# Gated linear-attention and token-mixing block with convolutional feed-forward for 2048 tokens

A Trainium2 kernel in raw Bass, and a series of changes to it. Each change is traced through the code, then its result is given.

The kernel walks four tiles of 512 tokens, and for each tile runs four heads, a gated mix, an output projection, a convolutional feed-forward and a down projection. Weights stream as units: the sync engine loads `raw`, the scalar engine makes `w_hi`, the gpsimd engine makes the remainder `w_lo`, and the tensor engine multiplies both parts into PSUM. The scalar and vector engines empty the banks, apply the activations and norms, and build the next operands in SBUF, where the temporaries share the ten slots of `pool`. Order between engines comes from semaphores alone: `evac` counts drained banks, `unit_done` counts finished weight units, and each `Steps` object turns a named step and a turn into a threshold on its own semaphore.

## The inputs

The reference program's inputs, by name, type and shape:

~~~text
x: float32 [1, 2048, 1024]
mix_norm: float32 [1, 1024]
w_in: float32 [1, 1024, 5120]
gm_ln_g: float32 [1, 512]
gm_ln_b: float32 [1, 512]
gm_ws: float32 [1, 4, 128, 128]
gm_bs: float32 [1, 4, 128]
hg_lb_logits: float32 [1, 512]
hg_norm_g: float32 [1, 128]
w_br_gm: float32 [1, 512, 1024]
w_br_hg: float32 [1, 512, 1024]
w_out: float32 [1, 1024, 1024]
ffn_norm: float32 [1, 1024]
w_up: float32 [1, 1024, 5632]
conv_w: float32 [1, 3, 5632]
conv_b: float32 [1, 5632]
w_down: float32 [1, 2816, 1024]
final_norm: float32 [1024]
~~~

## The kernel

This version passes the check below.

~~~python
import concourse.bass as bass
from concourse import mybir
F32 = mybir.dt.float32
F32R = mybir.dt.float32r
U32 = mybir.dt.uint32
ACT = mybir.ActivationFunctionType
ALU = mybir.AluOpType
P = 128
D = 1024
SEQ = 2048
TT = 512
NT = SEQ // TT
NC = TT // P
KD = D // P
NH = 4
FF = 2816
KF = FF // P
EPS = 1e-6
TINY = 1e-30
LB_MAX = 0.999
LEVELS = [1, 2, 4, 8, 16, 32, 64]
GM_CHUNK = 64
GM_BANKS = (2, 3, 5, 7)
U_FRONT = 0
U_MIX = U_FRONT + 6 * NH
U_OUT = U_MIX + 3 * KD
U_UP = U_OUT + KD
U_DOWN = U_UP + 2 * KF
UNITS = U_DOWN + 3 * KD
DOWN_SPLIT = [0, 8, 15, KF]
B_MIX = 3 * NH
B_OUT = B_MIX + KD
B_UP = B_OUT + KD // 2
B_DOWN = B_UP + KF
B_TILE = B_DOWN + KD // 2
C_MIXN, C_FFNN, C_FINN = 0, KD, 2 * KD
C_LB = 3 * KD
C_LNG = C_LB + NH
C_HGN = C_LNG + NH
C_CW = C_HGN + 1
C_CB = C_CW + 3 * 2 * KF
N_PAR = C_CB + 2 * KF
class Steps:
    def __init__(self, sem, names):
        self.sem, self.names, self.n = sem, names, 0
    def did(self, name):
        assert self.names[self.n % len(self.names)] == name, (self.names[self.n % len(self.names)], name)
        self.n += 1
        return self.sem, 1
    def at(self, name, turn):
        return self.sem, turn * len(self.names) + self.names.index(name) + 1
    def before(self, turn):
        return self.sem, turn * len(self.names)
def halves(ap, s):
    v = ap.rearrange("p (n two s) -> p n two s", two=2, s=s)
    return v[:, :, 0, :], v[:, :, 1, :]
def blocks(ap, s):
    return ap.rearrange("p (n s) -> p n s", s=s)
def spread(ap, s):
    return ap.unsqueeze(2).broadcast_to([P, ap.shape[1], s])
def build(nc, x_t, w_units, par, masks_in, ident_in, gm_wt, ln_b, gm_bs, out):
    top = [nc.sbuf_base + (-nc.sbuf_base) % 64]
    def place(name, shape, dt=F32, at=None):
        size = 4
        for n in shape[1:]:
            size *= n
        if at is None:
            at = top[0]
            top[0] += size + (-size) % 64
            assert top[0] <= nc.sbuf_usable_end, (name, top[0])
        return nc.alloc_sbuf_tensor_at(name, shape, dt, offset=at)
    def room(size):
        at = top[0]
        top[0] += size
        return at
    BLK = TT * 4
    raw = [place(f"raw{i}", [P, KD, P]) for i in range(2)]
    w_hi = [place(f"w_hi{i}", [P, KD, P], F32R) for i in range(2)]
    w_lo = [place(f"w_lo{i}", [P, KD, P], F32R) for i in range(2)]
    h_hi = place("h_hi", [P, KD, TT], F32R)
    at_lo = room(KD * BLK)
    h_lo = place("h_lo", [P, KD, TT], F32R, at_lo)
    x_in = place("x_in", [P, KD, TT], F32, at_lo)
    res = place("res", [P, KD, TT])
    carry = place("carry", [P, NH, P])
    state = place("state", [P, NC, P])
    halo = place("halo", [P, (NT + 1) * 2 * KF, 2])
    params = place("params", [P, N_PAR])
    lower = place("lower", [P, 4, NH])
    masks = place("masks", [P, NC * P + len(LEVELS) * NC * P // 2], U32)
    ident = place("ident", [P, P])
    ones = place("ones", [P, P])
    eps = place("eps", [P, 1])
    scratch = place("scratch", [P, 8])
    gm_w = place("gm_w", [P, NH, P])
    gm_b = place("gm_b", [P, NH, P])
    stats = place("stats", [P, NC, 6])
    moments = place("moments", [P, NC, 2])
    spreads = place("spreads", [P, 2, NC])
    arena = room(2 * KF * BLK)
    g_hi = place("g_hi", [P, KF, TT], F32R, arena)
    g_lo = place("g_lo", [P, KF, TT], F32R, arena + KF * BLK)
    a_hi = place("a_hi", [P, NH, TT], F32R, arena)
    a_lo = place("a_lo", [P, NH, TT], F32R, arena + 4 * BLK)
    b_hi = place("b_hi", [P, NH, TT], F32R, arena + 8 * BLK)
    b_lo = place("b_lo", [P, NH, TT], F32R, arena + 12 * BLK)
    y_at = arena + 16 * BLK
    y_hi = place("y_hi", [P, KD, TT], F32R, y_at)
    y_lo = place("y_lo", [P, KD, TT], F32R, y_at + KD * BLK)
    q0 = place("q0", [P, TT], F32, y_at)
    qp = place("qp", [P, TT], F32, y_at + BLK)
    kp = {s: place(f"kp{s}", [P, TT], F32, y_at + (2 + n) * BLK)
          for n, s in enumerate(LEVELS + [P])}
    q_right = {s: place(f"qr{s}", [P, TT // 2], F32, y_at + 10 * BLK + n * BLK // 2)
               for n, s in enumerate(LEVELS)}
    t_at = y_at + 14 * BLK
    total = {}
    for s in LEVELS + [P]:
        total[s] = place(f"total{s}", [P, TT // s], F32, t_at)
        t_at += TT // s * 4
    assert t_at <= y_at + 16 * BLK
    u_act = place("u_act", [P, NH, TT], F32, y_at + 16 * BLK)
    v_tok = place("v_tok", [P, NC, NH * P], F32, y_at + 20 * BLK)
    late = y_at + 24 * BLK
    og_act = place("og_act", [P, TT], F32, late)
    i_tok = place("i_tok", [P, TT], F32, late + BLK)
    k_tok = place("k_tok", [P, TT], F32, late + 2 * BLK)
    scores = place("scores", [P, TT], F32, late + 3 * BLK)
    assert late + 4 * BLK <= arena + 2 * KF * BLK
    SLOT = BLK + 64
    pool = room(10 * SLOT)
    def temp(name, slot, width=TT):
        return place(name, [P, width], F32, pool + slot * SLOT)
    sig_f, sig_nf, sig_q, sig_og = (temp(n, i) for i, n in enumerate(("sig_f", "sig_nf", "sig_q", "sig_og")))
    i_raw, v_act, o_sq, o_rms = temp("i_raw", 4), temp("v_act", 5), temp("o_sq", 6), temp("o_rms", 7)
    o_unit, b_f32 = temp("o_unit", 8), temp("b_f32", 9)
    sq_n, sum_n, rms_n, inv_n = temp("sq_n", 0), temp("sum_n", 1), temp("rms_n", 2), temp("inv_n", 3)
    h_f32 = [temp("h_f32a", 4), temp("h_f32b", 5)]
    sq_r, rms_r, inv_r, sum_r = temp("sq_r", 6), temp("rms_r", 7), temp("inv_r", 8), temp("sum_r", 9)
    conv = [temp("conv0", 0), temp("conv1", 1)]
    silu, g_f32 = temp("silu", 2), temp("g_f32", 3)
    z = [temp("z0", 4, TT + 2), temp("z1", 5, TT + 2)]
    gate_a, gate_b = [temp("ga0", 0), temp("ga1", 1)], [temp("gb0", 2), temp("gb1", 3)]
    gm_mix, a_f32 = temp("gm_mix", 8), temp("a_f32", 9)
    br_b, br_a, y_f32 = temp("br_b", 4), temp("br_a", 5), temp("y_f32", 6)
    lnb_row, bs_row = temp("lnb_row", 0), temp("bs_row", 1)
    bank = [nc.alloc_psum_tensor(f"bank{i}", [P, TT], F32) for i in range(8)]
    def sem(name):
        return nc.alloc_semaphore(name)
    consts_in, x_next_in, res_in, out_sent = sem("consts_in"), sem("x_next_in"), sem("res_in"), sem("out_sent")
    raw_in = [sem("raw_in0"), sem("raw_in1")]
    hi_made, lo_made, unit_done = sem("hi_made"), sem("lo_made"), sem("unit_done")
    evac = [sem("evac0"), sem("evac1")]
    N_CONST = 16 * 6
    head_act = Steps(sem("head_act"), ["sig_f", "sig_q", "sig_og", "i_tok", "k_tok", "v_tok", "o_sq", "o_rms"])
    head_pe = Steps(sem("head_pe"), ["i_tok", "s1", "diag", "k_tok", "s64_32", "s16_8", "s4_2", "v_tok", "update",
                                     "o", "o_sum"])
    names = ["forget", "floor", "qp1"]
    for s in LEVELS:
        names += [f"qr{s}", f"qp{2 * s}", f"kl{2 * s}", f"kr{2 * s}", f"t{2 * s}"]
    head_dve = Steps(sem("head_dve"), ["k"] + names + ["m1", "m0", "m64", "m32", "m16", "m8", "m4", "m2", "st0", "st1",
                                                       "st2", "st3", "st4", "inv", "unit", "b", "b_hi", "b_lo"])
    gm_dve = Steps(sem("gm_dve"), [f"bn{c}" for c in range(NC)] + [f"ag{c}" for c in range(NC)] + ["inv"]
                   + [f"vn{c}" for c in range(NC)]
                   + [f"{n}{h}" for h in range(NH) for n in ("mix", "a", "a_hi", "a_lo")])
    gm_act = Steps(sem("gm_act"), ["std"])
    gm_pe = Steps(sem("gm_pe"), [f"mix{h}" for h in range(NH)])
    mix_dve = Steps(sem("mix_dve"), [f"{n}{j}" for j in range(2) for n in ("b", "a", "y", "y_hi", "y_lo")])
    res_act = Steps(sem("res_act"), ["sq"])
    res_dve = Steps(sem("res_dve"), ["sum"])
    zero_dve = Steps(sem("zero_dve"), ["scores", "sum_out", "sum_down", "sum_n"])
    norm_pe = Steps(sem("norm_pe"), ["ssq"])
    norm_act = Steps(sem("norm_act"), ["rms"] + [f"hi{c}" for c in range(KD)])
    pre_act = Steps(sem("pre_act"), ["sq"])
    pre_dve = Steps(sem("pre_dve"), ["sum"])
    names = ["inv"]
    for a in range(0, KD, 4):
        names.append(f"f{a}")
        for c in range(a, a + 4):
            names += ([f"f{c + 1}"] if c + 1 < a + 4 else []) + [f"lo{c}"]
    norm_dve = Steps(sem("norm_dve"), names)
    up_act = Steps(sem("up_act"), ["silu"])
    up_dve = Steps(sem("up_dve"), ["c0", "d0", "e0", "c1", "d1", "e1", "g", "g_hi", "g_lo"])
    fin_pe, fin_act = Steps(sem("fin_pe"), ["ssq"]), Steps(sem("fin_act"), ["rms"])
    fin_dve = Steps(sem("fin_dve"), ["inv"] + [f"o{c}" for c in range(KD)])
    pro_dve, pro_act, pro_pe = sem("pro_dve"), sem("pro_act"), sem("pro_pe")
    def par_col(c, n=1):
        return params[:, c:c + n]
    def par_dyn(c, i):
        return params[:, bass.ds(c + i, 1)]
    mask_of, at = {0: masks[:, 0:TT]}, TT
    for s in LEVELS:
        mask_of[s] = masks[:, at:at + TT // 2]
        at += TT // 2
    level_place = {1: (3, 0), 64: (5, 0), 32: (5, 1), 16: (6, 0), 8: (6, 1), 4: (7, 0), 2: (7, 1)}
    def level_out(s):
        b, half = level_place[s]
        return bank[b][:, half * TT // 2:(half + 1) * TT // 2]
    block = nc.Block()
    block.__enter__()
    @block.sync
    def _(sp):
        def load(unit, slot):
            sp.dma_start(raw[slot][:, :, :], w_units[unit]).then_inc(raw_in[slot], 16)
        def stream(t, first, last):
            with sp.Fori(0, (last - first) // 2) as i:
                for j in range(2):
                    sp.wait_ge(lo_made, t * UNITS + i * 2 + (first + j + 1))
                    load(i * 2 + (first + j + 2), j)
        for a, b in ((params[:, :], par), (masks[:, :], masks_in), (ident[:, :], ident_in), (gm_w[:, :, :], gm_wt),
                     (lnb_row[:, :], ln_b.broadcast_to([P, NH * P])), (bs_row[:, :], gm_bs.broadcast_to([P, NH * P]))):
            sp.dma_start(a, b).then_inc(consts_in, 16)
        sp.dma_start(x_in[:, :, :], x_t[0]).then_inc(x_next_in, 16)
        load(0, 0)
        load(1, 1)
        with sp.Fori(0, NT) as t:
            stream(t, 0, 12)
            sp.wait_ge(*fin_dve.before(t))
            sp.wait_ge(pro_dve, 1)
            sp.dma_start(out[t], res[:, :, :]).then_inc(out_sent, 16)
            stream(t, 12, 24)
            sp.wait_ge(out_sent, t * 16 + 16)
            sp.dma_start(res[:, :, :], x_t[t]).then_inc(res_in, 16)
            stream(t, 24, U_DOWN + 4)
            sp.wait_ge(unit_done, t * UNITS + U_DOWN)
            sp.dma_start(x_in[:, :, :], x_t[t + 1]).then_inc(x_next_in, 16)
            stream(t, U_DOWN + 4, UNITS)
        sp.wait_ge(*fin_dve.before(NT))
        sp.dma_start(out[NT], res[:, :, :]).then_inc(out_sent, 16)
        sp.wait_ge(out_sent, 16 * (NT + 1))
    @block.gpsimd
    def _(po):
        with po.Fori(0, (NT * UNITS + 2) // 2) as i:
            for j in range(2):
                po.wait_ge(hi_made, i * 2 + (j + 1))
                po.tensor_tensor(w_lo[j][:, :, :], raw[j][:, :, :], w_hi[j][:, :, :].bitcast(F32),
                                 ALU.subtract).then_inc(lo_made, 1)
    @block.scalar
    def _(act):
        def weights_hi(t, u, i=0):
            slot = u % 2
            act.wait_ge(unit_done, t * UNITS + i + (u + 1))
            act.wait_ge(raw_in[slot], t * (8 * UNITS) + i * 8 + 16 * (u // 2 + 2))
            act.activation(w_hi[slot][:, :, :], raw[slot][:, :, :], ACT.Copy).then_inc(hi_made, 1)
        def pre_square(turn, c):
            act.wait_ge(x_next_in, turn * 16 + 16)
            act.wait_ge(*pre_dve.before(turn * KD + c))
            act.activation(sq_n[:, :], x_in[:, c, :], ACT.Square).then_inc(*pre_act.did("sq"))
        def norm_rms(turn):
            act.wait_ge(*norm_pe.at("ssq", turn))
            act.activation(rms_n[:, :], bank[2][:, :], ACT.Sqrt, bias=eps[:, 0:1],
                           scale=1.0 / D).then_inc(*norm_act.did("rms"))
        def norm_hi(turn, a, b):
            for c in range(a, b):
                act.wait_ge(*norm_dve.at(f"f{c}", turn))
                act.activation(h_hi[:, c, :], h_f32[c % 2][:, :], ACT.Copy).then_inc(*norm_act.did(f"hi{c}"))
        for j in range(2):
            act.wait_ge(raw_in[j], 16)
            act.activation(w_hi[j][:, :, :], raw[j][:, :, :], ACT.Copy).then_inc(hi_made, 1)
        act.wait_ge(pro_dve, 2)
        act.activation(lower[:, 1, :], lower[:, 0, :], ACT.Exp).then_inc(pro_act, 1)
        act.wait_ge(pro_pe, 1)
        for c in range(KD):
            pre_square(0, c)
        norm_rms(0)
        norm_hi(0, 0, KD)
        with act.Fori(0, NT) as t:
            with act.Fori(0, NH) as h:
                it = t * NH + h
                u = h * 6
                weights_hi(t, 0, u)
                act.activation(sig_f[:, :], bank[0][:, :], ACT.Sigmoid).then_inc(*head_act.did("sig_f"))
                act.activation(sig_nf[:, :], bank[0][:, :], ACT.Sigmoid, scale=-1.0).then_inc(evac[0], 1)
                weights_hi(t, 1, u)
                act.activation(sig_q[:, :], bank[1][:, :], ACT.Sigmoid).then_inc(*head_act.did("sig_q"))
                weights_hi(t, 2, u)
                act.activation(i_raw[:, :], bank[0][:, :], ACT.Copy).then_inc(evac[0], 1)
                weights_hi(t, 3, u)
                act.activation(sig_og[:, :], bank[1][:, :], ACT.Sigmoid).then_inc(*head_act.did("sig_og"))
                act.wait_ge(*head_pe.at("i_tok", it))
                act.activation(i_tok[:, :], bank[2][:, :], ACT.Copy).then_inc(*head_act.did("i_tok"))
                weights_hi(t, 4, u)
                act.activation(v_act[:, :], bank[0][:, :], ACT.Gelu).then_inc(evac[0], 1)
                act.wait_ge(*head_pe.at("k_tok", it))
                act.activation(k_tok[:, :], bank[2][:, :], ACT.Copy).then_inc(*head_act.did("k_tok"))
                weights_hi(t, 5, u)
                act.activation(u_act[:, h, :], bank[1][:, :], ACT.Gelu).then_inc(evac[1], 1)
                act.wait_ge(*head_pe.at("v_tok", it))
                act.activation(v_tok[:, :, bass.ts(h, P)], blocks(bank[3][:, :], P),
                               ACT.Copy).then_inc(*head_act.did("v_tok"))
                act.wait_ge(*head_pe.at("o", it))
                act.activation(o_sq[:, :], bank[4][:, :], ACT.Square).then_inc(*head_act.did("o_sq"))
                act.wait_ge(*head_pe.at("o_sum", it))
                act.activation(o_rms[:, :], bank[5][:, :], ACT.Sqrt, bias=eps[:, 0:1],
                               scale=1.0 / P).then_inc(*head_act.did("o_rms"))
            act.wait_ge(*gm_dve.at(f"ag{NC - 1}", t))
            act.activation(spreads[:, 0, :], moments[:, :, 1], ACT.Sqrt, bias=eps[:, 0:1]).then_inc(*gm_act.did("std"))
            def mix_pair(t, it, u):
                act.wait_ge(*mix_dve.before(it))
                for j in range(2):
                    weights_hi(t, U_MIX + 2 * j, u)
                    act.activation(gate_a[j][:, :], bank[0][:, :], ACT.Sigmoid).then_inc(evac[0], 1)
                    weights_hi(t, U_MIX + 2 * j + 1, u)
                    act.activation(gate_b[j][:, :], bank[1][:, :], ACT.Sigmoid).then_inc(evac[1], 1)
                for j in range(2):
                    weights_hi(t, U_MIX + 4 + j, u)
            with act.Fori(0, KD // 2) as p:
                mix_pair(t, t * (KD // 2) + p, p * 6)
            with act.Fori(0, KD // 2) as p:
                for j in range(2):
                    weights_hi(t, U_OUT + j, p * 2)
                    act.wait_ge(evac[j], t * B_TILE + p + (B_OUT + 1))
                    act.wait_ge(*res_dve.before(t * (2 * KD) + p * 2 + j))
                    act.activation(sq_r[:, :], res[:, p * 2 + j, :],
                                   ACT.Square).then_inc(*res_act.did("sq"))
            norm_rms(t * 2 + 1)
            norm_hi(t * 2 + 1, 0, KD)
            with act.Fori(0, KF) as f:
                it = t * KF + f
                act.wait_ge(*up_dve.before(it))
                for j in range(2):
                    weights_hi(t, U_UP + j, f * 2)
                    col = t * (2 * KF) + f + j * KF
                    act.activation(z[j][:, 0:2], halo[:, col, :], ACT.Copy)
                    act.activation(halo[:, col + 2 * KF, :], bank[j][:, TT - 2:TT], ACT.Copy)
                    act.activation(z[j][:, 2:TT + 2], bank[j][:, :], ACT.Copy).then_inc(evac[j], 1)
                act.wait_ge(*up_dve.at("e0", it))
                act.activation(silu[:, :], conv[0][:, :], ACT.Silu).then_inc(*up_act.did("silu"))
            for p in range(KD // 2):
                for j in range(2):
                    for part in range(3):
                        weights_hi(t, U_DOWN + 6 * p + 3 * j + part)
                        if p == 1 and part < 2:
                            for c in range(4 * j + 2 * part, 4 * j + 2 * part + 2):
                                pre_square(t + 1, c)
                        if p == 2 and j == 0 and part == 0:
                            norm_rms(t * 2 + 2)
                        if p >= 2 and j == 0 and part < 2:
                            norm_hi(t * 2 + 2, 4 * (p - 2) + 2 * part, 4 * (p - 2) + 2 * part + 2)
                    c = 2 * p + j
                    act.wait_ge(evac[j], t * B_TILE + (B_DOWN + p + 1))
                    act.wait_ge(*res_dve.before(t * (2 * KD) + KD + c))
                    act.activation(sq_r[:, :], res[:, c, :], ACT.Square).then_inc(*res_act.did("sq"))
            act.wait_ge(*fin_pe.at("ssq", t))
            act.activation(rms_r[:, :], bank[3][:, :], ACT.Sqrt, bias=eps[:, 0:1],
                           scale=1.0 / D).then_inc(*fin_act.did("rms"))
    @block.vector
    def _(dve):
        def pre_sum(turn, c):
            dve.wait_ge(*pre_act.at("sq", turn * KD + c))
            dve.tensor_tensor(sum_n[:, :], sum_n[:, :], sq_n[:, :], ALU.add).then_inc(*pre_dve.did("sum"))
        def norm_inv(turn):
            dve.wait_ge(*norm_act.at("rms", turn))
            dve.reciprocal(inv_n[:, :], rms_n[:, :]).then_inc(*norm_dve.did("inv"))
        def norm_parts(turn, src, col, a, b):
            def whole(c):
                dve.wait_ge(*norm_dve.at(f"lo{c - 2}" if c > 1 else "inv", turn))
                dve.scalar_tensor_tensor(out=h_f32[c % 2][:, :], in0=src[:, c, :], scalar=par_col(col + c),
                                         in1=inv_n[:, :], op0=ALU.mult, op1=ALU.mult).then_inc(*norm_dve.did(f"f{c}"))
            whole(a)
            for c in range(a, b):
                if c + 1 < b:
                    whole(c + 1)
                dve.wait_ge(*norm_act.at(f"hi{c}", turn))
                dve.tensor_tensor(h_lo[:, c, :], h_f32[c % 2][:, :], h_hi[:, c, :].bitcast(F32),
                                  ALU.subtract).then_inc(*norm_dve.did(f"lo{c}"))
        dve.memset(res[:, :, :], 0.0).then_inc(pro_dve, 1)
        dve.memset(carry[:, :, :], 0.0)
        dve.memset(halo[:, 0:2 * KF, :], 0.0)
        dve.memset(ones[:, :], 1.0)
        dve.memset(eps[:, :], EPS)
        dve.wait_ge(consts_in, N_CONST)
        dve.memset(gm_w[GM_CHUNK:P, :, 0:GM_CHUNK], 0.0)
        lb = par_col(C_LB, NH)
        dve.tensor_tensor(lower[:, 0, :], lb, lb, ALU.subtract).then_inc(pro_dve, 1)
        dve.wait_ge(pro_act, 1)
        dve.reciprocal(lower[:, 2, :], lower[:, 1, :]).then_inc(pro_dve, 1)
        dve.wait_ge(pro_dve, 3)
        dve.tensor_tensor(lower[:, 3, :], lower[:, 1, :], lower[:, 2, :], ALU.mult).then_inc(pro_dve, 1)
        dve.wait_ge(pro_dve, 4)
        dve.tensor_tensor(lower[:, 1, :], lower[:, 3, :], lower[:, 3, :], ALU.subtract).then_inc(pro_dve, 1)
        dve.wait_ge(pro_dve, 5)
        dve.tensor_scalar(lower[:, 2, :], lower[:, 1, :], 0.0, LB_MAX, ALU.max, ALU.min).then_inc(pro_dve, 1)
        dve.wait_ge(pro_dve, 6)
        dve.tensor_scalar(lower[:, 3, :], lower[:, 2, :], -1.0, 1.0, ALU.mult, ALU.add).then_inc(pro_dve, 1)
        dve.wait_ge(pro_pe, 1)
        dve.tensor_tensor(gm_b[:, :, :], blocks(bank[3][:, :], P), blocks(bs_row[:, :], P), ALU.add).then_inc(pro_dve, 1)
        dve.wait_ge(pro_dve, 8)
        dve.memset(sum_n[:, :], 0.0).then_inc(pro_dve, 1)
        dve.wait_ge(pro_dve, 9)
        for c in range(KD):
            pre_sum(0, c)
        norm_inv(0)
        norm_parts(0, x_in, C_MIXN, 0, KD // 2)
        norm_parts(0, x_in, C_MIXN, KD // 2, KD)
        with dve.Fori(0, NT) as t:
            dve.memset(scores[:, :], 0.0).then_inc(*zero_dve.did("scores"))
            with dve.Fori(0, NH) as h:
                it = t * NH + h
                used = t * B_TILE + h * 3
                keep = lower[:, 3, bass.ds(h, 1)]
                def then(name):
                    dve.wait_ge(*head_dve.at(name, it))
                dve.wait_ge(evac[0], used + 1)
                dve.tensor_scalar(kp[1][:, :], sig_nf[:, :], keep, None, ALU.mult).then_inc(*head_dve.did("k"))
                dve.wait_ge(*head_act.at("sig_f", it))
                dve.tensor_scalar(total[1][:, :], sig_f[:, :], keep, lower[:, 2, bass.ds(h, 1)], ALU.mult,
                                  ALU.add).then_inc(*head_dve.did("forget"))
                then("forget")
                dve.tensor_scalar(total[1][:, :], total[1][:, :], TINY, None, ALU.max).then_inc(*head_dve.did("floor"))
                dve.wait_ge(*head_act.at("sig_q", it))
                dve.tensor_tensor(q0[:, :], sig_q[:, :], bank[1][:, :], ALU.mult).then_inc(evac[1], 1)
                then("floor")
                dve.wait_ge(evac[1], used + 1)
                dve.tensor_tensor(qp[:, :], q0[:, :], total[1][:, :], ALU.mult).then_inc(*head_dve.did("qp1"))
                for s in LEVELS:
                    then(f"t{s}" if s > 1 else "qp1")
                    q_l, q_r = halves(qp[:, :], s)
                    k_l, k_r = halves(kp[s][:, :], s)
                    k2_l, k2_r = halves(kp[2 * s][:, :], s)
                    t_l, t_r = halves(total[s][:, :], 1)
                    t_l, t_r = t_l[:, :, 0], t_r[:, :, 0]
                    dve.tensor_copy(blocks(q_right[s][:, :], s), q_r).then_inc(*head_dve.did(f"qr{s}"))
                    then(f"qr{s}")
                    dve.tensor_tensor(q_r, blocks(q_right[s][:, :], s), spread(t_l, s),
                                      ALU.mult).then_inc(*head_dve.did(f"qp{2 * s}"))
                    dve.tensor_tensor(k2_l, k_l, spread(t_r, s), ALU.mult).then_inc(*head_dve.did(f"kl{2 * s}"))
                    dve.tensor_copy(k2_r, k_r).then_inc(*head_dve.did(f"kr{2 * s}"))
                    dve.tensor_tensor(total[2 * s][:, :], t_l, t_r, ALU.mult).then_inc(*head_dve.did(f"t{2 * s}"))
                dve.wait_ge(*head_act.at("sig_og", it))
                dve.tensor_tensor(og_act[:, :], sig_og[:, :], bank[1][:, :], ALU.mult).then_inc(evac[1], 1)
                for n, (s, made, before) in enumerate(((1, "s1", f"t{P}"), (0, "diag", "m1"), (64, "s64_32", "m0"),
                                                       (32, "s64_32", "m64"), (16, "s16_8", "m32"),
                                                       (8, "s16_8", "m16"), (4, "s4_2", "m8"), (2, "s4_2", "m4"))):
                    dve.wait_ge(*zero_dve.at("scores", t))
                    dve.wait_ge(*head_pe.at(made, it))
                    then(before)
                    dve.memset(scratch[:, n:n + 1], 0.0)
                    if s:
                        dve.copy_predicated(halves(scores[:, :], s)[1], blocks(mask_of[s], s),
                                            blocks(level_out(s), s)).then_inc(*head_dve.did(f"m{s}"))
                    else:
                        dve.copy_predicated(scores[:, :], mask_of[0], bank[4][:, :]).then_inc(*head_dve.did("m0"))
                dve.tensor_copy(state[:, 0, :], carry[:, h, :]).then_inc(*head_dve.did("st0"))
                dve.wait_ge(*head_pe.at("update", it))
                for c in range(NC):
                    then(f"st{c}")
                    dve.scalar_tensor_tensor(out=state[:, c + 1, :] if c + 1 < NC else carry[:, h, :],
                                             in0=state[:, c, :], scalar=total[P][:, c:c + 1],
                                             in1=bank[2][:, c * P:(c + 1) * P], op0=ALU.mult,
                                             op1=ALU.add).then_inc(*head_dve.did(f"st{c + 1}"))
                dve.wait_ge(*head_act.at("o_rms", it))
                dve.reciprocal(o_rms[:, :], o_rms[:, :]).then_inc(*head_dve.did("inv"))
                then("inv")
                dve.tensor_tensor(o_unit[:, :], o_rms[:, :], bank[4][:, :], ALU.mult).then_inc(*head_dve.did("unit"))
                then("unit")
                dve.scalar_tensor_tensor(out=b_f32[:, :], in0=o_unit[:, :], scalar=par_col(C_HGN), in1=og_act[:, :],
                                         op0=ALU.mult, op1=ALU.mult).then_inc(*head_dve.did("b"))
                then("b")
                dve.tensor_scalar(b_hi[:, h, :], b_f32[:, :], 1.0, None, ALU.mult).then_inc(*head_dve.did("b_hi"))
                then("b_hi")
                dve.tensor_tensor(b_lo[:, h, :], b_f32[:, :], b_hi[:, h, :].bitcast(F32),
                                  ALU.subtract).then_inc(*head_dve.did("b_lo"))
            dve.wait_ge(*head_act.at("v_tok", t * NH + (NH - 1)))
            for c in range(NC):
                dve.bn_stats(out=stats[:, c, :], in_=v_tok[:, c, :]).then_inc(*gm_dve.did(f"bn{c}"))
            dve.wait_ge(*gm_dve.at(f"bn{NC - 1}", t))
            dve.memset(scratch[:, 0:1], 0.0)
            for c in range(NC):
                dve.bn_aggr(out=moments[:, c, :], in_=stats[:, c, :]).then_inc(*gm_dve.did(f"ag{c}"))
            dve.wait_ge(*gm_act.at("std", t))
            dve.reciprocal(spreads[:, 1, :], spreads[:, 0, :]).then_inc(*gm_dve.did("inv"))
            dve.wait_ge(*gm_dve.at("inv", t))
            for c in range(NC):
                dve.tensor_scalar(v_tok[:, c, :], v_tok[:, c, :], moments[:, c, 0:1], spreads[:, 1, c:c + 1],
                                  ALU.subtract, ALU.mult).then_inc(*gm_dve.did(f"vn{c}"))
            for h in range(NH):
                dve.wait_ge(*gm_pe.at(f"mix{h}", t))
                dve.scalar_tensor_tensor(out=blocks(gm_mix[:, :], P), in0=blocks(bank[GM_BANKS[h]][:, :], P),
                                         scalar=par_col(C_LNG + h),
                                         in1=gm_b[:, h, :].unsqueeze(1).broadcast_to([P, NC, P]),
                                         op0=ALU.mult, op1=ALU.add).then_inc(*gm_dve.did(f"mix{h}"))
                dve.wait_ge(*gm_dve.at(f"mix{h}", t))
                dve.tensor_tensor(a_f32[:, :], gm_mix[:, :], u_act[:, h, :], ALU.mult).then_inc(*gm_dve.did(f"a{h}"))
                dve.wait_ge(*gm_dve.at(f"a{h}", t))
                dve.tensor_copy(a_hi[:, h, :], a_f32[:, :]).then_inc(*gm_dve.did(f"a_hi{h}"))
                dve.wait_ge(*gm_dve.at(f"a_hi{h}", t))
                dve.tensor_tensor(a_lo[:, h, :], a_f32[:, :], a_hi[:, h, :].bitcast(F32),
                                  ALU.subtract).then_inc(*gm_dve.did(f"a_lo{h}"))
            with dve.Fori(0, KD // 2) as p:
                it = t * (KD // 2) + p
                def then(name):
                    dve.wait_ge(*mix_dve.at(name, it))
                for j in range(2):
                    dve.wait_ge(unit_done, t * UNITS + p * 6 + (U_MIX + 4 + j + 1))
                    dve.wait_ge(evac[1], t * B_TILE + p * 2 + (B_MIX + j + 1))
                    dve.tensor_tensor(br_b[:, :], gate_b[j][:, :], bank[4 + j][:, :],
                                      ALU.mult).then_inc(*mix_dve.did(f"b{j}"))
                    dve.tensor_tensor(br_a[:, :], gate_a[j][:, :], bank[6 + j][:, :],
                                      ALU.mult).then_inc(*mix_dve.did(f"a{j}"))
                    then(f"a{j}")
                    dve.tensor_tensor(y_f32[:, :], br_a[:, :], br_b[:, :], ALU.add).then_inc(*mix_dve.did(f"y{j}"))
                    then(f"y{j}")
                    block_c = p * 2 + j
                    dve.tensor_scalar(y_hi[:, block_c, :], y_f32[:, :], 1.0, None,
                                      ALU.mult).then_inc(*mix_dve.did(f"y_hi{j}"))
                    then(f"y_hi{j}")
                    dve.tensor_tensor(y_lo[:, block_c, :], y_f32[:, :], y_hi[:, block_c, :].bitcast(F32),
                                      ALU.subtract).then_inc(*mix_dve.did(f"y_lo{j}"))
            dve.memset(sum_r[:, :], 0.0).then_inc(*zero_dve.did("sum_out"))
            with dve.Fori(0, KD // 2) as p:
                dve.wait_ge(*zero_dve.at("sum_out", t))
                dve.wait_ge(res_in, t * 16 + 16)
                for j in range(2):
                    dve.wait_ge(unit_done, t * UNITS + p * 2 + (U_OUT + j + 1))
                    res_c = res[:, p * 2 + j, :]
                    dve.tensor_tensor(res_c, res_c, bank[j][:, :], ALU.add).then_inc(evac[j], 1)
                    dve.wait_ge(*res_act.at("sq", t * (2 * KD) + p * 2 + j))
                    dve.tensor_tensor(sum_r[:, :], sum_r[:, :], sq_r[:, :], ALU.add).then_inc(*res_dve.did("sum"))
            norm_inv(t * 2 + 1)
            norm_parts(t * 2 + 1, res, C_FFNN, 0, KD // 2)
            norm_parts(t * 2 + 1, res, C_FFNN, KD // 2, KD)
            with dve.Fori(0, KF) as f:
                it = t * KF + f
                def then(name):
                    dve.wait_ge(*up_dve.at(name, it))
                for j in range(2):
                    ch = f + j * KF
                    dve.wait_ge(evac[j], t * B_TILE + f + (B_UP + 1))
                    dve.tensor_scalar(conv[j][:, :], z[j][:, 2:TT + 2], par_dyn(C_CW + 4 * KF, ch), par_dyn(C_CB, ch),
                                      ALU.mult, ALU.add).then_inc(*up_dve.did(f"c{j}"))
                    for tap, name, before in ((1, "d", "c"), (0, "e", "d")):
                        then(f"{before}{j}")
                        dve.scalar_tensor_tensor(out=conv[j][:, :], in0=z[j][:, tap:TT + tap],
                                                 scalar=par_dyn(C_CW + 2 * KF * tap, ch), in1=conv[j][:, :],
                                                 op0=ALU.mult, op1=ALU.add).then_inc(*up_dve.did(f"{name}{j}"))
                dve.wait_ge(*up_act.at("silu", it))
                then("e1")
                dve.tensor_tensor(g_f32[:, :], silu[:, :], conv[1][:, :], ALU.mult).then_inc(*up_dve.did("g"))
                then("g")
                dve.tensor_scalar(g_hi[:, f, :], g_f32[:, :], 1.0, None, ALU.mult).then_inc(*up_dve.did("g_hi"))
                then("g_hi")
                dve.tensor_tensor(g_lo[:, f, :], g_f32[:, :], g_hi[:, f, :].bitcast(F32),
                                  ALU.subtract).then_inc(*up_dve.did("g_lo"))
            dve.memset(sum_r[:, :], 0.0).then_inc(*zero_dve.did("sum_down"))
            dve.memset(sum_n[:, :], 0.0).then_inc(*zero_dve.did("sum_n"))
            dve.wait_ge(*zero_dve.at("sum_n", t))
            for p in range(KD // 2):
                if p == 2:
                    norm_inv(t * 2 + 2)
                if p >= 2:
                    norm_parts(t * 2 + 2, x_in, C_MIXN, 4 * (p - 2), 4 * (p - 1))
                for j in range(2):
                    if p == 1:
                        for c in range(4 * j, 4 * j + 4):
                            pre_sum(t + 1, c)
                    c = 2 * p + j
                    dve.wait_ge(unit_done, t * UNITS + (U_DOWN + 3 * c + 3))
                    dve.tensor_tensor(res[:, c, :], res[:, c, :], bank[j][:, :], ALU.add).then_inc(evac[j], 1)
                    dve.wait_ge(*res_act.at("sq", t * (2 * KD) + KD + c))
                    dve.tensor_tensor(sum_r[:, :], sum_r[:, :], sq_r[:, :], ALU.add).then_inc(*res_dve.did("sum"))
            dve.wait_ge(*fin_act.at("rms", t))
            dve.reciprocal(inv_r[:, :], rms_r[:, :]).then_inc(*fin_dve.did("inv"))
            dve.wait_ge(*fin_dve.at("inv", t))
            for c in range(KD):
                dve.scalar_tensor_tensor(out=res[:, c, :], in0=res[:, c, :], scalar=par_col(C_FINN + c),
                                         in1=inv_r[:, :], op0=ALU.mult, op1=ALU.mult).then_inc(*fin_dve.did(f"o{c}"))
    @block.tensor
    def _(pe):
        def products(t, u, i, dst, rhs_hi, rhs_lo, n, first=True, last=True, off=0, ready=None, done=True):
            slot = u % 2
            if ready is None:
                pe.wait_ge(hi_made, t * UNITS + i + (u + 1))
                for k in range(n):
                    pe.matmul(dst, w_hi[slot][:, off + k, :], rhs_hi(k), start=first and k == 0, stop=False)
                    pe.matmul(dst, w_hi[slot][:, off + k, :], rhs_lo(k), start=False, stop=False)
                pe.wait_ge(lo_made, t * UNITS + i + (u + 1))
                for k in range(n):
                    mm = pe.matmul(dst, w_lo[slot][:, off + k, :], rhs_hi(k), start=False, stop=last and k == n - 1)
            else:
                pe.wait_ge(lo_made, t * UNITS + i + (u + 1))
                for k in range(n):
                    pe.wait_ge(*ready(k))
                    pe.matmul(dst, w_hi[slot][:, off + k, :], rhs_hi(k), start=first and k == 0, stop=False)
                    pe.matmul(dst, w_hi[slot][:, off + k, :], rhs_lo(k), start=False, stop=False)
                    mm = pe.matmul(dst, w_lo[slot][:, off + k, :], rhs_hi(k), start=False, stop=last and k == n - 1)
            if done:
                mm.then_inc(unit_done, 1)
        def from_h(t, u, i, b, uses, ready=None):
            pe.wait_ge(evac[b], uses)
            products(t, u, i, bank[b][:, :], lambda k: h_hi[:, k, :], lambda k: h_lo[:, k, :], KD, ready=ready)
        def norm_sum(turn):
            mm = pe.matmul(bank[2][:, :], ones[:, :], sum_n[:, :], start=True, stop=True)
            mm.then_inc(*norm_pe.did("ssq"))
        def flip(dst, src):
            for c in range(NC):
                mm = pe.transpose(dst[:, c * P:(c + 1) * P], src[:, c * P:(c + 1) * P], ident[:, :])
            return mm
        def level(s):
            dst = level_out(s)
            for c in range(NC):
                mm = pe.matmul(dst[:, c * P // 2:(c + 1) * P // 2], kp[s][:, c * P:(c + 1) * P],
                               q_right[s][:, c * P // 2:(c + 1) * P // 2], start=True, stop=True)
            return mm
        pe.wait_ge(consts_in, N_CONST)
        pe.wait_ge(pro_dve, 2)
        for h in range(NH):
            mm = pe.matmul(bank[3][:, h * P:(h + 1) * P], lnb_row[:, h * P:(h + 1) * P], gm_w[:, h, :],
                           start=True, stop=True)
        mm.then_inc(pro_pe, 1)
        pe.wait_ge(*pre_dve.at("sum", KD - 1))
        norm_sum(0)
        with pe.Fori(0, NT) as t:
            with pe.Fori(0, NH) as h:
                pe.wait_ge(*norm_dve.at(f"lo{KD - 1}", t * 2))
                it = t * NH + h
                u = h * 6
                used = t * B_TILE + h * 3
                from_h(t, 0, u, 0, used)
                from_h(t, 1, u, 1, used)
                from_h(t, 2, u, 0, used + 1)
                from_h(t, 3, u, 1, used + 1)
                pe.wait_ge(evac[0], used + 2)
                flip(bank[2], i_raw).then_inc(*head_pe.did("i_tok"))
                pe.wait_ge(*head_dve.at("qr1", it))
                level(1).then_inc(*head_pe.did("s1"))
                for c in range(NC):
                    cols = slice(c * P, (c + 1) * P)
                    mm = pe.matmul(bank[4][:, cols], kp[1][:, cols], q0[:, cols], start=True, stop=True)
                mm.then_inc(*head_pe.did("diag"))
                from_h(t, 4, u, 0, used + 2)
                pe.wait_ge(*head_act.at("i_tok", it))
                pe.wait_ge(*head_dve.at(f"t{P}", it))
                flip(bank[2], kp[P]).then_inc(*head_pe.did("k_tok"))
                for a, b in ((64, 32), (16, 8), (4, 2)):
                    level(a)
                    level(b).then_inc(*head_pe.did(f"s{a}_{b}"))
                from_h(t, 5, u, 1, used + 2)
                pe.wait_ge(evac[0], used + 3)
                pe.wait_ge(*head_dve.at("m2", it))
                flip(bank[3], v_act).then_inc(*head_pe.did("v_tok"))
                pe.wait_ge(*head_act.at("k_tok", it))
                for c in range(NC):
                    cols = slice(c * P, (c + 1) * P)
                    mm = pe.matmul(bank[2][:, cols], k_tok[:, cols], i_tok[:, cols], start=True, stop=True)
                mm.then_inc(*head_pe.did("update"))
                for c in range(NC):
                    cols = slice(c * P, (c + 1) * P)
                    pe.matmul(bank[4][:, cols], i_tok[:, cols], scores[:, cols], start=True, stop=False)
                    pe.wait_ge(*head_dve.at(f"st{c}", it))
                    mm = pe.matmul(bank[4][:, cols], state[:, c, :], qp[:, cols], start=False, stop=True)
                mm.then_inc(*head_pe.did("o"))
                pe.wait_ge(*head_act.at("o_sq", it))
                pe.wait_ge(*head_dve.at("st4", it))
                pe.matmul(bank[5][:, :], ones[:, :], o_sq[:, :], start=True,
                          stop=True).then_inc(*head_pe.did("o_sum"))
            def gates(u, used):
                for j in range(2):
                    from_h(t, U_MIX + 2 * j, u, 0, used + j)
                    from_h(t, U_MIX + 2 * j + 1, u, 1, used + j)
            def branches(u, it, a_ready=None):
                pe.wait_ge(*mix_dve.before(it))
                for j in range(2):
                    products(t, U_MIX + 4 + j, u, bank[4 + j][:, :], lambda k: b_hi[:, k, :],
                             lambda k: b_lo[:, k, :], NH, done=False)
                    products(t, U_MIX + 4 + j, u, bank[6 + j][:, :], lambda k: a_hi[:, k, :],
                             lambda k: a_lo[:, k, :], NH, off=NH, ready=a_ready if j == 0 else None)
            gates(0, t * B_TILE + B_MIX)
            pe.wait_ge(*gm_dve.at(f"vn{NC - 1}", t))
            for h in range(NH):
                for c in range(NC):
                    mm = pe.matmul(bank[GM_BANKS[h]][:, c * P:(c + 1) * P], v_tok[:, c, h * P:(h + 1) * P],
                                   gm_w[:, h, :], start=True, stop=True)
                mm.then_inc(*gm_pe.did(f"mix{h}"))
            pe.wait_ge(*head_dve.at("b_lo", t * NH + (NH - 1)))
            branches(0, t * (KD // 2), lambda k: gm_dve.at(f"a_lo{k}", t))
            with pe.Fori(1, KD // 2) as p:
                gates(p * 6, t * B_TILE + p * 2 + B_MIX)
                branches(p * 6, t * (KD // 2) + p)
            def project(i, uses, ready=None):
                for j in range(2):
                    pe.wait_ge(evac[j], uses)
                    products(t, U_OUT + j, i, bank[j][:, :], lambda k: y_hi[:, k, :], lambda k: y_lo[:, k, :], KD,
                             ready=ready if j == 0 else None)
            project(0, t * B_TILE + B_OUT, lambda k: mix_dve.at(f"y_lo{k % 2}", t * (KD // 2) + k // 2))
            with pe.Fori(1, KD // 2) as p:
                project(p * 2, t * B_TILE + p + B_OUT)
            pe.wait_ge(*res_dve.before(t * (2 * KD) + KD))
            pe.matmul(bank[2][:, :], ones[:, :], sum_r[:, :], start=True, stop=True).then_inc(*norm_pe.did("ssq"))
            ready = lambda k: norm_dve.at(f"lo{k}", t * 2 + 1)
            from_h(t, U_UP, 0, 0, t * B_TILE + B_UP, ready=ready)
            from_h(t, U_UP + 1, 0, 1, t * B_TILE + B_UP)
            with pe.Fori(1, KF) as f:
                for j in range(2):
                    from_h(t, U_UP + j, f * 2, j, t * B_TILE + f + B_UP)
            def down(c, i, ready=None):
                j = c % 2
                for part in range(3):
                    a, b = DOWN_SPLIT[part], DOWN_SPLIT[part + 1]
                    if part == 2 and ready:
                        pe.wait_ge(*ready)
                    products(t, U_DOWN + 3 * c + part, i, bank[j][:, :], lambda k: g_hi[:, a + k, :],
                             lambda k: g_lo[:, a + k, :], b - a, first=part == 0, last=part == 2)
            pe.wait_ge(*up_dve.at("g_lo", t * KF + (KF - 2)))
            for c in range(4):
                pe.wait_ge(evac[c % 2], t * B_TILE + (B_DOWN + c // 2))
                down(c, 0, up_dve.at("g_lo", t * KF + (KF - 1)) if c == 0 else None)
            pe.wait_ge(*pre_dve.before((t + 1) * KD + KD))
            norm_sum(t * 2 + 2)
            with pe.Fori(2, KD // 2) as p:
                for c in range(2):
                    pe.wait_ge(evac[c], t * B_TILE + p + B_DOWN)
                    down(c, p * 6)
            pe.wait_ge(*res_dve.before(t * (2 * KD) + 2 * KD))
            pe.matmul(bank[3][:, :], ones[:, :], sum_r[:, :], start=True, stop=True).then_inc(*fin_pe.did("ssq"))
    block.__exit__(None, None, None)
_ORDER = ("x_t", "w_units", "par", "masks_in", "ident_in", "gm_wt", "ln_b", "gm_bs")
def _columns(a):
    import numpy as np
    return np.asarray(a).reshape(-1, P).T
def _units(inputs):
    import numpy as np
    def unit(w, col, k0=0, k1=None):
        a = np.asarray(w)[k0 * P:None if k1 is None else k1 * P, col * P:(col + 1) * P]
        return a.reshape(-1, P, P).transpose(1, 0, 2)
    w_in, w_up, w_down = inputs["w_in"][0], inputs["w_up"][0], inputs["w_down"][0]
    u_at, v_at, q_at, f_at, i_at, og_at = (NH * n for n in range(6))
    ga_at, gb_at = 6 * NH, 6 * NH + KD
    out = np.zeros((UNITS + 2, P, KD, P), np.float32)
    n = 0
    for h in range(NH):
        for at in (f_at, q_at, i_at, og_at, v_at, u_at):
            out[n] = unit(w_in, at + h)
            n += 1
    for c in range(0, KD, 2):
        for at in (ga_at + c, gb_at + c, ga_at + c + 1, gb_at + c + 1):
            out[n] = unit(w_in, at)
            n += 1
        for j in range(2):
            out[n, :, :NH] = unit(inputs["w_br_hg"][0], c + j)
            out[n, :, NH:] = unit(inputs["w_br_gm"][0], c + j)
            n += 1
    for c in range(KD):
        out[n] = unit(inputs["w_out"][0], c)
        n += 1
    for f in range(KF):
        out[n], out[n + 1] = unit(w_up, f), unit(w_up, KF + f)
        n += 2
    for c in range(KD):
        for a, b in zip(DOWN_SPLIT, DOWN_SPLIT[1:]):
            out[n, :, :b - a] = unit(w_down, c, a, b)
            n += 1
    out[n:] = out[:2]
    return out
def _masks():
    import numpy as np
    j = np.arange(P)[:, None]
    parts = [np.tile(j == np.arange(P)[None], (1, NC))]
    for s in LEVELS:
        i = np.arange(P // 2)[None]
        parts.append(np.tile((j // (2 * s) == i // s) & (j % (2 * s) < s), (1, NC)))
    return np.concatenate(parts, axis=1).astype(np.uint32)
def kernel(**inputs):
    import numpy as np
    import concourse.bacc as bacc
    from concourse.bass_utils import run_bass_kernel_spmd
    inputs = {k: np.asarray(v) for k, v in inputs.items()}
    x_t = np.zeros((NT + 1, P, KD, TT), np.float32)
    x_t[:NT] = inputs["x"][0].reshape(NT, TT, KD, P).transpose(0, 3, 2, 1)
    par = np.zeros((P, N_PAR), np.float32)
    for at, a in ((C_MIXN, inputs["mix_norm"][0]), (C_FFNN, inputs["ffn_norm"][0]), (C_FINN, inputs["final_norm"]),
                  (C_LB, inputs["hg_lb_logits"][0]), (C_LNG, inputs["gm_ln_g"][0]), (C_HGN, inputs["hg_norm_g"][0]),
                  (C_CW, inputs["conv_w"][0]), (C_CB, inputs["conv_b"][0])):
        cols = _columns(a)
        par[:, at:at + cols.shape[1]] = cols
    arrays = {
        "x_t": x_t,
        "w_units": _units(inputs),
        "par": par,
        "masks_in": _masks(),
        "ident_in": np.eye(P, dtype=np.float32),
        "gm_wt": np.ascontiguousarray(inputs["gm_ws"][0].transpose(2, 0, 1)),
        "ln_b": np.ascontiguousarray(inputs["gm_ln_b"][0:1]),
        "gm_bs": np.ascontiguousarray(inputs["gm_bs"][0].reshape(1, NH * P)),
    }
    nc = bacc.Bacc("TRN2", target_bir_lowering=False, num_devices=1)
    args = [nc.dram_tensor(n, arrays[n].shape, mybir.dt.from_np(arrays[n].dtype), kind="ExternalInput").ap()
            for n in _ORDER]
    out = nc.dram_tensor("out", (NT + 1, P, KD, TT), F32, kind="ExternalOutput").ap()
    build(nc, *args, out)
    r = run_bass_kernel_spmd(nc, [arrays], core_ids=[0])
    got = r.results[0]["out"][1:]
    return np.ascontiguousarray(got.transpose(0, 3, 2, 1).reshape(1, SEQ, D))
~~~

## The check

Each version is built for the chip and then run in the instruction-level simulator with its race detector on. The run must end, and the outputs must be finite and agree with the reference within bounds. A version can fail by a data race (a PSUM bank conflict among them), a semaphore race, a deadlock, NaN or inf, wrong values, a read of memory that it has not written, or a refusal by the build. The simulator fills memory that was never written with NaN and refuses most reads of bytes that still belong to an earlier tile.

## Change 1, to the kernel above

~~~diff
--- before.py
+++ after.py
@@ -354,7 +354,7 @@
             dve.reciprocal(inv_n[:, :], rms_n[:, :]).then_inc(*norm_dve.did("inv"))
         def norm_parts(turn, src, col, a, b):
             def whole(c):
-                dve.wait_ge(*norm_dve.at(f"lo{c - 2}" if c > 1 else "inv", turn))
+                dve.wait_ge(*norm_dve.at("inv", turn))
                 dve.scalar_tensor_tensor(out=h_f32[c % 2][:, :], in0=src[:, c, :], scalar=par_col(col + c),
                                          in1=inv_n[:, :], op0=ALU.mult, op1=ALU.mult).then_inc(*norm_dve.did(f"f{c}"))
             whole(a)
@@ -366,7 +366,7 @@
                                   ALU.subtract).then_inc(*norm_dve.did(f"lo{c}"))
         dve.memset(res[:, :, :], 0.0).then_inc(pro_dve, 1)
         dve.memset(carry[:, :, :], 0.0)
-        dve.memset(halo[:, 0:2 * KF, :], 0.0)
+        dve.memset(halo[:, :, :], 0.0)
         dve.memset(ones[:, :], 1.0)
         dve.memset(eps[:, :], EPS)
         dve.wait_ge(consts_in, N_CONST)
~~~

In `norm_parts`, `whole` now waits for `inv` at every `c` instead of for `lo{c - 2}` from the third block on, and the start-up memset of `halo` covers the whole buffer. Two things are to be checked: whether every write of `h_f32[c % 2]` comes after both reads of its previous contents, and whether the memset of `halo` is ordered before every access to `halo` by the scalar engine.

In `norm_parts` the vector queue runs `f0`, `f1`, `lo0`, `f2`, `lo1` and onwards. `h_f32[0]` is written by `f0`, read by the scalar engine's `hi0` and by `lo0`, then written by `f2`. The scalar read is covered, because `dve.wait_ge(*norm_act.at(f"hi{c}", turn))` stands ahead of `lo0`. On turn 0 `norm_dve` counts `inv` as 1, `f0` as 2, `f1` as 3 and `lo0` as 4. Ahead of `f2` the wait asks for 1, which was met before `f0`. The `hi0` wait reaches back only to `f0`, for which `hi0` waited. The Trainium skill's VectorE page calls the flush between two ops a start-to-start gap and not a data-visibility fence.

The `halo` memset precedes the `tensor_tensor` on `lower[:, 0, :]` in the strict FIFO vector queue. That instruction makes `pro_dve` 2, and the scalar engine passes `act.wait_ge(pro_dve, 2)` long before its first `halo` access, so this place holds.

What remains is `h_f32[0]`: `f2` overwrites it with no semaphore showing that the read by `lo0` has ended.

Verdict: it fails with a data race.

Result: the version failed with a data race.

~~~text
RaceCondition: Single-core race (core 0)
WRITE(h_f32a_127) without proper synchronization with prior op READ(h_f32a_127) which is DVE instruction #26, but this WRITE is only synchronized with DVE instructions through #24.
Prior Instruction I-1099 : DVE TensorTensor wait:S[norm_act]>=2 out=[dt.float32r@h_lo_56_set:[[4096, 128], [1, 512]]] in=[dt.float32@h_f32a_127_set:[[512, 128], [1, 512]], dt.float32@h_hi_55_set:[[4096, 128], [1, 512]]] op=AluOpType.subtract  update:S[norm_dve]++1
[cut]
~~~

## Change 2, to the kernel above

~~~diff
--- before.py
+++ after.py
@@ -28,11 +28,12 @@
 U_DOWN = U_UP + 2 * KF
 UNITS = U_DOWN + 3 * KD
 DOWN_SPLIT = [0, 8, 15, KF]
-B_MIX = 3 * NH
+B_FRONT = 1
+B_MIX = B_FRONT + 3 * NH
 B_OUT = B_MIX + KD
 B_UP = B_OUT + KD // 2
 B_DOWN = B_UP + KF
-B_TILE = B_DOWN + KD // 2
+B_TILE = B_DOWN + KD // 2 - B_FRONT
 C_MIXN, C_FFNN, C_FINN = 0, KD, 2 * KD
 C_LB = 3 * KD
 C_LNG = C_LB + NH
@@ -41,16 +42,16 @@
 C_CB = C_CW + 3 * 2 * KF
 N_PAR = C_CB + 2 * KF
 class Steps:
-    def __init__(self, sem, names):
-        self.sem, self.names, self.n = sem, names, 0
+    def __init__(self, sem, names, head_start=0):
+        self.sem, self.names, self.n, self.head_start = sem, names, 0, head_start
     def did(self, name):
         assert self.names[self.n % len(self.names)] == name, (self.names[self.n % len(self.names)], name)
         self.n += 1
         return self.sem, 1
     def at(self, name, turn):
-        return self.sem, turn * len(self.names) + self.names.index(name) + 1
+        return self.sem, turn * len(self.names) + (self.names.index(name) + 1 + self.head_start)
     def before(self, turn):
-        return self.sem, turn * len(self.names)
+        return self.sem, turn * len(self.names) + self.head_start
 def halves(ap, s):
     v = ap.rearrange("p (n two s) -> p n two s", two=2, s=s)
     return v[:, :, 0, :], v[:, :, 1, :]
@@ -165,14 +166,14 @@
                    + [f"{n}{h}" for h in range(NH) for n in ("mix", "a", "a_hi", "a_lo")])
     gm_act = Steps(sem("gm_act"), ["std"])
     gm_pe = Steps(sem("gm_pe"), [f"mix{h}" for h in range(NH)])
-    mix_dve = Steps(sem("mix_dve"), [f"{n}{j}" for j in range(2) for n in ("b", "a", "y", "y_hi", "y_lo")])
+    mix_dve = Steps(sem("mix_dve"), [f"{n}{j}" for j in range(2) for n in ("b", "a", "y", "y_hi", "y_lo")], 1)
     res_act = Steps(sem("res_act"), ["sq"])
-    res_dve = Steps(sem("res_dve"), ["sum"])
+    res_dve = Steps(sem("res_dve"), ["sum"], 1)
     zero_dve = Steps(sem("zero_dve"), ["scores", "sum_out", "sum_down", "sum_n"])
     norm_pe = Steps(sem("norm_pe"), ["ssq"])
     norm_act = Steps(sem("norm_act"), ["rms"] + [f"hi{c}" for c in range(KD)])
     pre_act = Steps(sem("pre_act"), ["sq"])
-    pre_dve = Steps(sem("pre_dve"), ["sum"])
+    pre_dve = Steps(sem("pre_dve"), ["sum"], 1)
     names = ["inv"]
     for a in range(0, KD, 4):
         names.append(f"f{a}")
@@ -180,9 +181,9 @@
             names += ([f"f{c + 1}"] if c + 1 < a + 4 else []) + [f"lo{c}"]
     norm_dve = Steps(sem("norm_dve"), names)
     up_act = Steps(sem("up_act"), ["silu"])
-    up_dve = Steps(sem("up_dve"), ["c0", "d0", "e0", "c1", "d1", "e1", "g", "g_hi", "g_lo"])
+    up_dve = Steps(sem("up_dve"), ["c0", "d0", "e0", "c1", "d1", "e1", "g", "g_hi", "g_lo"], 1)
     fin_pe, fin_act = Steps(sem("fin_pe"), ["ssq"]), Steps(sem("fin_act"), ["rms"])
-    fin_dve = Steps(sem("fin_dve"), ["inv"] + [f"o{c}" for c in range(KD)])
+    fin_dve = Steps(sem("fin_dve"), ["inv"] + [f"o{c}" for c in range(KD)], 1)
     pro_dve, pro_act, pro_pe = sem("pro_dve"), sem("pro_act"), sem("pro_pe")
     def par_col(c, n=1):
         return params[:, c:c + n]
@@ -255,6 +256,7 @@
                 act.wait_ge(*norm_dve.at(f"f{c}", turn))
                 act.activation(h_hi[:, c, :], h_f32[c % 2][:, :], ACT.Copy).then_inc(*norm_act.did(f"hi{c}"))
         for j in range(2):
+            act.sem_inc(evac[j], 1)
             act.wait_ge(raw_in[j], 16)
             act.activation(w_hi[j][:, :, :], raw[j][:, :, :], ACT.Copy).then_inc(hi_made, 1)
         act.wait_ge(pro_dve, 2)
@@ -364,6 +366,8 @@
                 dve.wait_ge(*norm_act.at(f"hi{c}", turn))
                 dve.tensor_tensor(h_lo[:, c, :], h_f32[c % 2][:, :], h_hi[:, c, :].bitcast(F32),
                                   ALU.subtract).then_inc(*norm_dve.did(f"lo{c}"))
+        for steps in (mix_dve, res_dve, pre_dve, up_dve, fin_dve):
+            dve.sem_inc(steps.sem, steps.head_start)
         dve.memset(res[:, :, :], 0.0).then_inc(pro_dve, 1)
         dve.memset(carry[:, :, :], 0.0)
         dve.memset(halo[:, 0:2 * KF, :], 0.0)
@@ -397,7 +401,7 @@
             dve.memset(scores[:, :], 0.0).then_inc(*zero_dve.did("scores"))
             with dve.Fori(0, NH) as h:
                 it = t * NH + h
-                used = t * B_TILE + h * 3
+                used = t * B_TILE + h * 3 + B_FRONT
                 keep = lower[:, 3, bass.ds(h, 1)]
                 def then(name):
                     dve.wait_ge(*head_dve.at(name, it))
@@ -615,7 +619,7 @@
                 pe.wait_ge(*norm_dve.at(f"lo{KD - 1}", t * 2))
                 it = t * NH + h
                 u = h * 6
-                used = t * B_TILE + h * 3
+                used = t * B_TILE + h * 3 + B_FRONT
                 from_h(t, 0, u, 0, used)
                 from_h(t, 1, u, 1, used)
                 from_h(t, 2, u, 0, used + 1)
~~~

The change starts `evac` and five `Steps` semaphores at one through `sem_inc`, and raises thresholds through `B_FRONT` and `head_start`. Two things are to be checked: whether every wait on `evac`, through `used`, `B_MIX`, `B_OUT`, `B_UP` and `B_DOWN`, counts the added increment exactly once in each turn of `t`, and whether every wait on the five `Steps` semaphores includes the `head_start` that `sem_inc` supplies.

Each turn of `t` raises `evac[0]` by 12 in the heads, 8 in the gates, 4 in the output blocks, 22 in the feed-forward and 4 in the down blocks. That is 50, and `B_TILE` is 47 + 4 - 1 = 50; `evac[1]` gets the same counts. `act.sem_inc(evac[j], 1)` runs once, outside the loop over `t`. The offsets are 13, 21, 25 and 47, each one above the drains that precede its phase, and both definitions of `used` end in `+ B_FRONT`. Every `evac` wait is built from one of these, so it asks for its drains plus one in every turn. The first tensor engine waits ask for 1, and the only wait ahead of the two `sem_inc` calls is the one on `raw_in[0]`, fed by a load that waits for nothing.

The vector engine opens by adding 1 to the five `Steps` semaphores. Waits on these go only through `at` and `before`, and both add `head_start` once, outside the product with `turn`: `fin_dve.before(t)` is 9t + 1. At turn 0 `before` gives 1, which needs the `sem_inc` alone. The other `Steps` objects keep 0 and receive no extra increment.

Verdict: it passes the check.

Result: the version passed the check.

## Change 3, to the kernel above

~~~diff
--- before.py
+++ after.py
@@ -366,7 +366,7 @@
                                   ALU.subtract).then_inc(*norm_dve.did(f"lo{c}"))
         dve.memset(res[:, :, :], 0.0).then_inc(pro_dve, 1)
         dve.memset(carry[:, :, :], 0.0)
-        dve.memset(halo[:, 0:2 * KF, :], 0.0)
+        dve.memset(halo[:, :, :], 0.0)
         dve.memset(ones[:, :], 1.0)
         dve.memset(eps[:, :], EPS)
         dve.wait_ge(consts_in, N_CONST)
~~~

The start-up memset of `halo` now zeroes all `(NT + 1) * 2 * KF` column pairs instead of the first `2 * KF`. Two things are to be checked: whether the memset is ordered before the scalar engine's first access to `halo`, and whether each pair that is copied into `z[j][:, 0:2]` holds zeros for the first tile and the preceding tile's last two columns afterwards.

The memset stands in the vector queue ahead of the `tensor_tensor` on `lower[:, 0, :]`, the instruction that brings `pro_dve` to 2. The Trainium skill's PSUM page gives the VectorE queue as strict FIFO, with an increment fired on completion, so `pro_dve` at 2 shows the memset done. `act.wait_ge(pro_dve, 2)` stands in the scalar prologue, and the scalar engine touches `halo` only inside the loop over `KF`. Reads and writes of all 220 pairs therefore come after the memset.

With `KF` = 22, tile t reads pairs 44t to 44t + 43 into `z[j][:, 0:2]` and writes `bank[j][:, TT - 2:TT]` to pairs 44(t + 1) to 44(t + 1) + 43. Tile 0 reads 0 to 43, which only the memset wrote: zeros. Tile 3 writes 176 to 219, the end of the buffer. Each pair from 44 to 175 is overwritten one tile before it is read, and pairs 176 to 219 are never read. The copy of `z` queued behind each such write raises `evac[j]`; the waits ahead of `down` ask for all 22 at `B_DOWN`, and the scalar engine waits for those units' `unit_done` before the next tile. No stale zero is read.

Verdict: it passes the check.

Result: the version passed the check.
